# A change to a kernel

A Trainium2 kernel in Tile for eight cores. Each change is traced through the code before it is run; then its result is given, and at the end why.

## The inputs

From the reference program:

~~~python
D_MODEL = 2048
BATCH = 1
SEQ = 512
DEPTH = 1
HEAD_DIM = 64
A_HEADS = 16
A_KV_HEADS = 2
WINDOW = 128
BLOCK = 128
B_HEADS = 16
KV_RANK = 256
IDX_HEADS = 16
IDX_DIM = 64
TOPK_MAX = 256
NUM_BUCKETS = 32
MAX_DISTANCE = 128
D_FF = 5632
CONV_WIDTH = 3
EPS = 1e-6
NEG_INF = -1e30
IDX_SCALE = IDX_DIM ** -0.5 * IDX_HEADS ** -0.5
MIX_WIDTH = (A_HEADS + B_HEADS) * HEAD_DIM
A_Q = A_HEADS * HEAD_DIM
A_KV = A_KV_HEADS * HEAD_DIM
B_Q = B_HEADS * HEAD_DIM
I_Q = IDX_HEADS * IDX_DIM
IN_WIDTH = A_Q + 2 * A_KV + B_Q + KV_RANK + I_Q + IDX_DIM + IDX_HEADS
SPLIT_POINTS = (
    A_Q,
    A_Q + A_KV,
    A_Q + 2 * A_KV,
    A_Q + 2 * A_KV + B_Q,
    A_Q + 2 * A_KV + B_Q + KV_RANK,
    A_Q + 2 * A_KV + B_Q + KV_RANK + I_Q,
    A_Q + 2 * A_KV + B_Q + KV_RANK + I_Q + IDX_DIM,
)
kernel_name = "hymba_swa_dsa_convffn_adaln"
_drawn_inputs = setup_float32
def setup_float32(seed: int = 0) -> dict:
    key = jax.random.key(0)
    ks = jax.random.split(key, 20)
    f32 = jnp.float32
    nrm = lambda k, shape, s: jax.random.normal(k, shape, f32) * s
    return {
        "x": nrm(ks[0], (BATCH, SEQ, D_MODEL), 1.0),
        "c": nrm(ks[1], (BATCH, D_MODEL), 1.0),
        "w_mod": nrm(ks[2], (DEPTH, D_MODEL, 6 * D_MODEL), D_MODEL ** -0.5),
        "b_mod": nrm(ks[3], (DEPTH, 6 * D_MODEL), 0.02),
        "norm_attn": 1.0 + nrm(ks[4], (DEPTH, D_MODEL), 0.02),
        "w_in": nrm(ks[5], (DEPTH, D_MODEL, IN_WIDTH), D_MODEL ** -0.5),
        "attn_sinks": nrm(ks[6], (DEPTH, A_HEADS), 0.5),
        "kv_norm": 1.0 + nrm(ks[7], (DEPTH, KV_RANK), 0.02),
        "w_uk": nrm(ks[8], (DEPTH, B_HEADS, KV_RANK, HEAD_DIM), KV_RANK ** -0.5),
        "w_uv": nrm(ks[9], (DEPTH, B_HEADS, KV_RANK, HEAD_DIM), KV_RANK ** -0.5),
        "rel_bias": nrm(ks[10], (NUM_BUCKETS, A_HEADS + B_HEADS), 0.3),
        "w_out": nrm(ks[11], (DEPTH, MIX_WIDTH, D_MODEL), MIX_WIDTH ** -0.5),
        "norm_ffn": 1.0 + nrm(ks[12], (DEPTH, D_MODEL), 0.02),
        "w_up": nrm(ks[13], (DEPTH, D_MODEL, 2 * D_FF), D_MODEL ** -0.5),
        "conv_w": nrm(ks[14], (DEPTH, CONV_WIDTH, D_FF), CONV_WIDTH ** -0.5),
        "conv_b": nrm(ks[15], (DEPTH, D_FF), 0.02),
        "w_down": nrm(ks[16], (DEPTH, D_FF, D_MODEL), D_FF ** -0.5),
        "norm_final": 1.0 + nrm(ks[17], (D_MODEL,), 0.02),
    }
def setup_float32(seed=0):
    import zlib
    import numpy as np
    out = dict(_drawn_inputs(seed))
    spreads = {}
    factors = {'norm_attn': 5.738,
     'attn_sinks': 38.955,
     'kv_norm': 8.0,
     'norm_ffn': 4.123,
     'conv_b': 6.907,
     'norm_final': 8.224}
    for name, (base, spread) in spreads.items():
        noise = np.random.default_rng([zlib.crc32(name.encode()), seed]).standard_normal(out[name].shape)
        drawn = base * np.exp(spread * noise) if base else spread * noise
        out[name] = __import__('jax').numpy.asarray(drawn.astype(out[name].dtype))
    for name, factor in factors.items():
        out[name] = (out[name] * factor).astype(out[name].dtype)
    return out
def setup_inputs():
    return {k: jnp.asarray(v).astype(jnp.bfloat16) for k, v in setup_float32(0).items()}
~~~

## The kernel

This version passes the check below. Parts that the changes do not touch are left out, as marked.

~~~python
import math
import numpy as np
import ml_dtypes
import concourse.bass as bass
from concourse import mybir
F32 = mybir.dt.float32
F32R = mybir.dt.float32r
BF = mybir.dt.bfloat16
OP = mybir.AluOpType
AF = mybir.ActivationFunctionType
AX = mybir.AxisListType
G8 = [list(range(8))]
NEG = -1e30
NBF = ml_dtypes.bfloat16
# ... lines 15 to 22 left out
def kernel(tc, ins, outs):
    nc = tc.nc
    pe, act, dve, pool_e, sync = nc.tensor, nc.scalar, nc.vector, nc.gpsimd, nc.sync
    pid = nc.sync.partition_id()
# ... lines 27 to 51 left out
    c_oneh = nc.inline_tensor(oneh.astype(NBF), name="c_oneh")
    c_aug = nc.inline_tensor(aug.astype(NBF), name="c_aug")
    c_cm = nc.inline_tensor(cm.astype(NBF), name="c_cm")
    gscr = nc.dram_tensor("gscr", [4, 640], BF)
    w_mod, w_in = ins["w_mod"][0], ins["w_in"][0]
    x_d = ins["x"][0]
    win_v = w_in.rearrange("(k p) c -> p k c", p=128)
    wmod_v = w_mod.rearrange("(k p) c -> p k c", p=128)
    Pc = tc.sbuf_pool(name="persist", bufs=1)
    P = Pc.__enter__()
    PSc = tc.psum_pool(name="ps", bufs=1)
    PS = PSc.__enter__()
    I32 = mybir.dt.int32
    def rsqrt_ops(v, w, tag, put):
# ... lines 66 to 71 left out
        put(lambda: dve.tensor_scalar(out=yy.bitcast(I32), in0=tt.bitcast(I32), scalar1=-1, scalar2=0x5F3759DF, op0=OP.mult, op1=OP.add))
        put(lambda: dve.tensor_scalar(out=hh_, in0=v, scalar1=-0.5, scalar2=None, op0=OP.mult))
        for it in range(3):
            put(lambda: dve.tensor_tensor(out=tt, in0=yy, in1=yy, op=OP.mult))
            put(lambda: dve.tensor_tensor(out=tt, in0=tt, in1=hh_, op=OP.mult))
            put(lambda it=it: dve.scalar_tensor_tensor(out=(v if it == 2 else yy), in0=tt, scalar=1.5, in1=yy, op0=OP.add, op1=OP.mult))
    def rsqrt(v, w, tag):
        rsqrt_ops(v, w, tag, lambda f: f())
    def psA(name, shape=(128, 512), dt=F32):
        return PS.tile(list(shape), dt, name=name, tag="A", bufs=4)
    def psB(name, shape=(128, 512), dt=F32):
        return PS.tile(list(shape), dt, name=name, tag="B", bufs=2)
    def psX(name, shape=(128, 512), dt=F32):
        return PS.tile(list(shape), dt, name=name, tag="X", bufs=2)
# ... lines 86 to 99 left out
    rel = P.tile([34, 4], BF, name="rel")
    xown = P.tile([128, 4, 256], BF, name="xown")
    bst = P.tile([128, 4, 512], BF, name="bst")
    rst = P.tile([128, 4], F32, name="rst")
# ... lines 104 to 106 left out
    wt = P.tile([128, 16], F32, name="wt")
# ... lines 108 to 111 left out
    thr = P.tile([128, 1], F32, name="thr")
    snk = P.tile([128, 2], F32, name="snk")
    mid_c = tc.sbuf_pool(name="mid", bufs=1)
    M = mid_c.__enter__()
    kia = M.tile([128, 8, 2, 64], BF, name="kia")
    qr = M.tile([128, 2, 8, 64], BF, name="qr")
    cka = M.tile([128, 8, 2, 64], F32R, name="cka")
    mka = M.tile([128, 8, 256], BF, name="mka")
# ... lines 120 to 126 stand in the diff
    wqi = E.tile([128, 16, 128], BF, name="wqi")
    wkw = E.tile([128, 16, 80], BF, name="wkw")
    qih = E.tile([128, 16, 128], BF, name="qih")
    qil = E.tile([128, 16, 128], BF, name="qil")
    kwh = E.tile([128, 16, 80], BF, name="kwh")
    kwl = E.tile([128, 16, 80], BF, name="kwl")
    gj = E.tile([128, 128], F32, name="gj")
    wms = [E.tile([128, 16, 256], BF, name="wm%d" % s_) for s_ in range(2)]
    xT = E.tile([128, 16, 512], BF, name="xT")
    xTr = E.tile([128, 16, 512], F32R, name="xTr")
    xo = E.tile([128, 16, 2, 64], BF, name="xo")
    xor_ = E.tile([128, 16, 64], F32R, name="xor_")
# ... lines 139 to 145 stand in the diff
    qs = E.tile([128, 2, 8, 64], BF, name="qs")
    kf = E.tile([128, 64], F32, name="kf")
    S = E.tile([128, 256], F32, name="S")
    cand = E.tile([128, 128], F32, name="cand")
# ... lines 150 to 156 stand in the diff
    def seg_load(dst, s_):
        sync.dma_start(out=dst, in_=wmod_v[:, :, bass.ds(pid * 256 + s_ * 2048, 256)])
    def gate(dst, src):
        pool_e.tensor_copy(out=dst, in_=src)
    def matvec(wt_, s_):
        mp = psX("mp", (128, 2, 2))
        for q in range(2):
            for k in range(16):
                pe.matmul(mp[:, q, :], lhsT=wt_[:, k, q * 128:(q + 1) * 128], rhs=csl[:, k, :], start=(k == 0), stop=(k == 15))
        tmp = P.tile([128, 2], F32, name="mvt%d" % s_)
        dve.tensor_tensor(out=tmp[:], in0=mp[:, :, 0], in1=vec1[:, s_ * 2:2 + s_ * 2], op=OP.add)
        dve.tensor_tensor(out=mod[:, s_ * 2:s_ * 2 + 2], in0=tmp[:], in1=mp[:, :, 1], op=OP.add)
    def biascol(raw, lo_, n_, name, dup=False, scale=1.0):
        mp = psX("bp", (128, 2))
        for d in range(2 if dup else 1):
            for k in range(16):
                pe.matmul(mp[d * 64:d * 64 + n_, :], lhsT=raw[:, k, lo_:lo_ + n_], rhs=shl[:, k, :], start=(k == 0), stop=(k == 15))
        t0 = P.tile([128, 1], F32, name=name + "0")
        t = P.tile([128, 1], F32, name=name)
        act.activation(out=t0[:], in_=mp[:, 0:1], func=AF.Copy, scale=scale)
        act.activation(out=t[:], in_=mp[:, 1:2], func=AF.Identity, scale=scale, bias=t0[:])
        return t
    def biasrow(raw, lo_, n_, name):
        mp = psX("br", (2, n_))
        for k in range(16):
            pe.matmul(mp[:], lhsT=shl[:, k, :], rhs=raw[:, k, lo_:lo_ + n_], start=(k == 0), stop=(k == 15))
        t0 = P.tile([2, n_], F32, name=name + "0")
        act.copy(out=t0[:], in_=mp[:])
        mb = psX("brb", (128, n_))
        pe.matmul(mb[:], lhsT=onesf[0:2, :], rhs=t0[:], start=True, stop=True)
        t = P.tile([128, n_], F32, name=name)
        act.copy(out=t[:], in_=mb[:])
        return t
    def rowbc(col, name, ntile, w):
        bp_ = psX("rb", (128, ntile * w))
        dg = E.tile([128, ntile, w], F32, name=name + "d", tag="rbd%d" % ntile, bufs=1)
        for n in range(ntile):
            dve.tensor_scalar(out=dg[0:w, n, :], in0=identf[0:w, 0:w], scalar1=col[0:w, n:n + 1], scalar2=None, op0=OP.mult)
        for n in range(ntile):
            pe.matmul(bp_[:, n * w:(n + 1) * w], lhsT=onesf[0:w, :], rhs=dg[0:w, n, :], start=True, stop=True)
        t = E.tile([128, ntile * w], F32, name=name, tag="rbt%d" % ntile, bufs=1)
        act.copy(out=t[:], in_=bp_[:])
        return t
    def wftile(name, dt=F32R):
        return E.tile([128, 16, 128], dt, name=name, tag="wf", bufs=3)
    sched = tc.manual_schedule()
    sched.__enter__()
    act.dma_start(out=cst[:], in_=ins["c"][0].rearrange("(k p) -> k p", p=128))
    act.dma_start(out=cb[:], in_=c_bf[:, :])
    act.dma_start(out=stg1[12:28, :], in_=ins["norm_attn"][0].rearrange("(k p) -> k p", p=128))
    act.dma_start(out=stg1[30:32, :], in_=ins["kv_norm"][0].rearrange("(q p) -> q p", p=128))
    act.dma_start(out=stg1[0:12, :], in_=ins["b_mod"][0].rearrange("(s q p) -> s q p", s=6, p=128)[:, bass.ds(pida * 2, 2), :])
    act.dma_start(out=stg1[28:30, :], in_=ins["norm_ffn"][0].rearrange("(q p) -> q p", p=128)[bass.ds(pida * 2, 2), :])
    act.dma_start(out=wqi[:], in_=win_v[:, :, bass.ds(pida * 128 + 2560, 128)])
# ... lines 211 to 215 left out
    cp = psB("cp", (128, 16), BF)
# ... lines 217 to 222 left out
    warm = psA("warm")
# ... lines 224 to 226 left out
    vp1 = psB("vp1", (128, 32), BF)
    vec1 = P.tile([128, 32], F32, name="vec1")
    mp1 = psX("mp", (128, 2, 2))
    mp0 = psX("mp", (128, 2, 2))
# ... lines 231 to 236 left out
    for s_, mp_ in ((1, mp1), (0, mp0)):
        tmp = P.tile([128, 2], F32, name="mvt%d" % s_)
        dve.tensor_tensor(out=tmp[:], in0=mp_[:, :, 0], in1=vec1[:, s_ * 2:2 + s_ * 2], op=OP.add)
        dve.tensor_tensor(out=mod[:, s_ * 2:s_ * 2 + 2], in0=tmp[:], in1=mp_[:, :, 1], op=OP.add)
# ... lines 241 to 243 left out
    with tc.collective(replica_groups=G8, shared_outs=[m1a[:]], sems=1) as cc:
        inc = cc.remote_dma_broadcast_einops(m1a[:], m1s[:], remote_sem=cc.sems[0], repeat="R p f -> S p R f")
        cc.wait_inc(cc.sems[0], inc, acquire=[m1a[:]])
    def x_load(q):
        sync.dma_start(out=xs[:, :, q * 512:(q + 1) * 512], in_=x_v[:, :, q * 512:(q + 1) * 512])
    gate(wkw[0:1, 0, 0:1], m1s[0:1, 0:1])
    x_load(0)
    sync.dma_start(out=wkw[:], in_=win_v[:, :, 3584:3664])
# ... lines 252 to 254 left out
    sync.dma_start(out=cmask[:], in_=c_cm[bass.ds(pid, 1), :, :].rearrange("c p f -> (c p) f"))
    sync.dma_start(out=wka[:], in_=win_v[:, :, bass.ds(kvh * 64 + 1024, 64)])
    sync.dma_start(out=wva[:], in_=win_v[:, :, bass.ds(kvh * 64 + 1152, 64)])
    for rt in range(2):
        sync.dma_start(out=wuk[:, rt], in_=ins["w_uk"][0].rearrange("h (rt p) d -> rt p h d", p=128)[rt][:, bass.ds(pid * 2, 2), :])
        sync.dma_start(out=wuv[:, rt], in_=ins["w_uv"][0].rearrange("h (rt p) d -> rt p h d", p=128)[rt][:, bass.ds(pid * 2, 2), :])
    sync.dma_start(out=sinkb[:], in_=ins["attn_sinks"][0:1, bass.ds(pid * 2, 2)].to_broadcast([128, 2]))
    av = P.tile([128, 16], F32, name="av")
    shl = P.tile([128, 16, 2], BF, name="shl")
    avb = av[:].unsqueeze(2)
    dve.scalar_tensor_tensor(out=av[:].rearrange("p (r m) -> p r m", m=2), in0=m1a[:, :, 2:4], scalar=1.0, in1=vec1[:, 12:28].rearrange("p (r m) -> p r m", m=2), op0=OP.add, op1=OP.mult)
# ... lines 266 to 268 left out
    qif, kwf = wftile("qif", F32), wftile("kwf", F32)
    halves = [slice(0, 8), slice(8, 16)]
    for ks in halves:
        dve.tensor_tensor(out=qif[:, ks, :], in0=wqi[:, ks, :], in1=avb[:, ks].to_broadcast([128, 8, 128]), op=OP.mult)
        act.copy(out=qih[:, ks, :], in_=qif[:, ks, :])
# ... lines 274 to 276 left out
    bqi = biascol(wqi, 0, 128, "bqi")
    def xT_block(q):
        for h_ in range(2):
            xp = psA("xp", (128, 2, 512), BF)
# ... lines 281 to 285 left out
            if h_ == 0:
                act.copy(out=xT[:, ks, :], in_=xp[:])
            else:
                dve.tensor_copy(out=xT[:, ks, :], in_=xp[:])
        ks = slice(q * 4, q * 4 + 4)
        for d in range(2):
            v = xT[:, ks, :].rearrange("p k (n t) -> p k n t", n=4)[:, :, :, bass.ds(pidp * 16, 16)]
            pool_e.tensor_copy(out=xo[:, ks, d, :].rearrange("p k (n i) -> p k n i", n=4), in_=v)
    qip = psA("qip")
    def qi_block(q):
        for k in range(q * 4, q * 4 + 4):
            pe.matmul(qip[:], lhsT=qih[:, k, :], rhs=xT[:, k, :], start=(k == 0), stop=False)
            pe.matmul(qip[:], lhsT=qil[:, k, :], rhs=xT[:, k, :], start=False, stop=(k == 15))
    def x_sq(q, n, on_act):
        xi = xs[:, n, q * 512:(q + 1) * 512]
        if on_act:
            act.activation(out=junk_a, in_=xi, func=AF.Square, accum_out=ssqp[:, n, q:q + 1])
        else:
            dve.scalar_tensor_tensor(out=junk_d, in0=xi, scalar=1.0, in1=xi, op0=OP.mult, op1=OP.mult, accum_out=ssqp[:, n, q:q + 1])
    xT_block(0)
    for ks in halves:
        pool_e.tensor_tensor(out=kwf[:, ks, 0:80], in0=wkw[:, ks, :], in1=avb[:, ks].to_broadcast([128, 8, 80]), op=OP.mult)
    for n in range(4):
        x_sq(0, n, n < 2)
    bki = biascol(wkw, 0, 64, "bki", dup=True)
    xT_block(1)
    qi_block(0)
    for ks in halves:
        act.copy(out=kwh[:, ks, :], in_=kwf[:, ks, 0:80])
        pool_e.tensor_tensor(out=kwl[:, ks, :], in0=kwf[:, ks, 0:80], in1=kwh[:, ks, :], op=OP.subtract)
# ... lines 316 to 324 left out
        x_sq(3, n, n < 2)
    gr = psB("gr", (128, 128))
    for k in range(16):
        l = xo[:, k].rearrange("p d t -> p (d t)")
        pe.matmul(gr[:], lhsT=l, rhs=l, start=(k == 0), stop=(k == 15))
    qi_block(3)
    pool_e.tensor_tensor(out=wvs[:], in0=wva[:], in1=avb.to_broadcast([128, 16, 64]), op=OP.mult)
    wq3 = M.tile([128, 8192], BF, name="wq3", tag="oga", bufs=1)
# ... lines 333 to 341 stand in the diff
    dve.tensor_reduce(out=st5[:, 0:4], in_=ssqp[:], axis=AX.X, op=OP.add)
    dve.tensor_copy(out=st5[:, 4:5], in_=stdo[:])
    dve.tensor_scalar(out=st5[:], in0=st5[:], scalar1=1.0 / 2048, scalar2=1e-6, op0=OP.mult, op1=OP.add)
    dve.tensor_copy(out=rs5[:], in_=st5[:])
    rsqrt(rs5[:], 5, "x")
# ... lines 347 to 356 stand in the diff
    qf = E.tile([128, 512], F32, name="qf", tag="pj", bufs=1)
    dve.scalar_tensor_tensor(out=qf[:], in0=stdB[:], scalar=bqi[:], in1=qip[:], op0=OP.mult, op1=OP.add)
# ... lines 359 to 364 stand in the diff
            for d in range(2):
                pe.matmul(kip[d * 64:(d + 1) * 64, :], lhsT=w_[:, k, 0:64], rhs=xo[:, k, 0, :], start=(k == 0 and w_ is kwh), stop=(k == 15 and w_ is kwl))
    dve.tensor_tensor(out=kf[:], in0=kip[:], in1=rBo[:], op=OP.mult)
    dve.tensor_scalar(out=kf[:], in0=kf[:], scalar1=bki[:], scalar2=None, op0=OP.add)
    dve.tensor_copy(out=kis[:, 0, :], in_=kf[:])
    dve.tensor_tensor(out=kis[:, 1, :], in0=kf[:], in1=kis[:, 0, :], op=OP.subtract)
    dve.tensor_tensor(out=qsv[:, 1], in0=qfv, in1=qsv[:, 0], op=OP.subtract)
    with tc.collective(replica_groups=G8, shared_outs=[qr[:], kia[:]], sems=2) as cc:
        inc2 = cc.remote_dma_broadcast_einops(kia[:], kis[:], remote_sem=cc.sems[1], repeat="R p b t -> S p R b t")
# ... lines 374 to 394 stand in the diff
    sync.dma_start(out=bst[:], in_=src)
    sync.dma_start(out=xown[:], in_=x_v[:, :, bass.ds(pid * 256, 256)])
    sync.dma_start(out=nfin[:], in_=ins["norm_final"][bass.ds(pid * 256, 256)].unsqueeze(0).to_broadcast([128, 256]))
    for w in range(3):
        sync.dma_start(out=stg[w * 6:w * 6 + 5, :], in_=ins["conv_w"][0][w, bass.ds(pid * 704, 640)].rearrange("(j p) -> j p", p=128))
# ... lines 400 to 412 stand in the diff
        pool_e.tensor_tensor(out=wcf[rt][:], in0=wckv[:, :, rt * 128:(rt + 1) * 128], in1=avb.to_broadcast([128, 16, 128]), op=OP.mult)
    wc_scale(0)
# ... lines 415 to 421 stand in the diff
        for r2 in range(2):
            R = rp * 2 + r2
            for ti, (qx, kx) in enumerate(((0, 0), (1, 0), (0, 1))):
                for g in range(2):
                    for j in range(2):
# ... lines 427 to 442 stand in the diff
        act.copy(out=t1[:], in_=pp[:])
        pool_e.tensor_tensor(out=t2[:], in0=t1[:], in1=rstB[:], op=OP.mult)
        o = M.tile([128, 512], F32R, name=name, tag=name, bufs=1)
        act.activation(out=o[:], in_=t2[:], func=AF.Identity, bias=b_[:], scale=scale)
        return o
    sel = {"r": 0}
    fill = []
    def fillers(n_):
        for _ in range(min(n_, len(fill))):
            fill.pop(0)()
    def select(n_, per=0):
        for r in range(sel["r"], sel["r"] + n_):
            cur = S if r == 0 else wk
            dve.max(out=cand[:, r * 8:(r + 1) * 8], in_=cur[:])
            fillers(per)
            if r < 15:
# ... lines 459 to 483 stand in the diff
        sps = [psA("sA%d" % j, (128, 256)) for j in range(2)]
        for j in range(2):
            o = sps[j][:, 0:nk]
            pe.matmul(o, lhsT=qaT[j * 64:(j + 1) * 64, n * 128:(n + 1) * 128], rhs=kaT[j * 64:(j + 1) * 64, kb0 * 128:kb0 * 128 + nk], start=True, stop=False)
            pe.matmul(o, lhsT=rident, rhs=bst[:, j, 512 - nk:512], start=False, stop=True)
        sw[n] = dict(sps=sps, kb0=kb0, nk=nk)
    def swa_max(n):
        d = sw[n]
        sps, nk = d["sps"], d["nk"]
        d["nm"] = nm = P.tile([128, 2], F32, name="nmA", tag="nmA", bufs=4)
        for j in range(2):
            dve.tensor_reduce(out=nm[:, j:j + 1], in_=sps[j][:, 0:nk], axis=AX.X, op=OP.max)
    def swa_soft(n):
        d = sw[n]
        sps, nk, nm = d["sps"], d["nk"], d["nm"]
        den, es = [P.tile([128, 2], F32, name=x + "A", tag=x + "A", bufs=4) for x in ("den", "es")]
        for j in range(2):
            pool_e.tensor_scalar(out=nm[:, j:j + 1], in0=nm[:, j:j + 1], scalar1=snk[:, j:j + 1], scalar2=-1.0, op0=OP.max, op1=OP.mult)
        pr = M.tile([128, 2, 256], BF, name="prA", tag="prA", bufs=2)
        for j in range(2):
            act.activation(out=pr[:, j, 0:nk], in_=sps[j][:, 0:nk], func=AF.Exp, bias=nm[:, j:j + 1], accum_out=den[:, j:j + 1])
        for j in range(2):
            act.activation(out=es[:, j:j + 1], in_=snk[:, j:j + 1], func=AF.Exp, bias=nm[:, j:j + 1])
        pool_e.tensor_tensor(out=den[:], in0=den[:], in1=es[:], op=OP.add)
        pool_e.tensor_tensor(out=den[:], in0=den[:], in1=mone[:], op=OP.pow)
        for j in range(2):
            pool_e.tensor_scalar(out=pr[:, j, 0:nk], in0=pr[:, j, 0:nk], scalar1=den[:, j:j + 1], scalar2=None, op0=OP.mult)
        d["pr"] = pr
    oap = psB("oap")
    def swa_pv(n):
        d = sw[n]
        pr, kb0, nb = d["pr"], d["kb0"], d["nk"] // 128
        tpp = psB("tpA", (128, 2, 2, 128), BF)
        for j in range(2):
            for b in range(nb):
                pe.transpose(tpp[:, j, b, :], pr[:, j, b * 128:(b + 1) * 128], ident)
        pt = M.tile([128, 2, 2, 128], BF, name="ptA", tag="ptA", bufs=2)
        act.copy(out=pt[:, :, 0:nb, :], in_=tpp[:, :, 0:nb, :])
# ... lines 522 to 542 stand in the diff
        fill.append(lambda rt=rt: dve.scalar_tensor_tensor(out=kcs[:, rt, :], in0=ckf[:, rt, :], scalar=vec1[:, 30 + rt:31 + rt], in1=crs[:], op0=OP.mult, op1=OP.mult))
    swa_max(0)
    select(1, 1)
# ... lines 546 to 570 stand in the diff
    dve.tensor_reduce(out=thr[:], in_=mx, axis=AX.X, op=OP.min)
# ... lines 572 to 582 stand in the diff
    late_c = tc.sbuf_pool(name="late", bufs=1, reuse_waits="tile")
    L = late_c.__enter__()
    wus = [L.tile([128, 8, 1408], BF, name="wu0")]
    actl = L.tile([128, 2, 8, 512], BF, name="actl")
    wo = L.tile([128, 16, 256], BF, name="wo")
    wus.append(L.tile([128, 8, 1408], BF, name="wu1"))
    wd = L.tile([128, 6, 8, 256], BF, name="wd")
    h2t = L.tile([128, 8256], BF, name="h2t")
    h2a = h2t[:, 0:8192].rearrange("p (m r t) -> p m r t", m=2, r=8)
    wup_v = ins["w_up"][0].rearrange("(r m p) c -> p m r c", m=2, p=128)
    wdn_v = ins["w_down"][0].rearrange("(r f) c -> r f c", r=8)
    def wu_load(m_, h_):
        w = wus[m_]
        if h_ == 0:
            sync.dma_start(out=w[:, :, 0:704], in_=wup_v[:, m_, :, bass.ds(pid * 704, 704)])
            sync.dma_start(out=w[:, :, 704:768], in_=wup_v[:, m_, :, bass.ds(pid * 704 + 5632 + 640, 64)])
        else:
            sync.dma_start(out=w[:, :, 768:1408], in_=wup_v[:, m_, :, bass.ds(pid * 704 + 5632, 640)])
# ... lines 601 to 607 left out
    vp = psX("vp", (128, 24), BF)
    pe.transpose(vp[:], stg[:], ident[0:24, 0:24])
    vec = P.tile([128, 24], F32, name="vec")
    act.copy(out=vec[:], in_=vp[:])
    gate(wo[0:1, 0, 0:1], mka[0:1, 0, 0:1])
    sync.dma_start(out=wo[:], in_=ins["w_out"][0].rearrange("(k p) c -> p k c", p=128)[:, :, bass.ds(pid * 256, 256)])
    seg_load(segv[0], 4)
    ccv = cka[:].rearrange("p r b (n i) -> p b n r i", n=4)
    wukr = L.tile([128, 2, 128], F32R, name="wukr")
    pool_e.tensor_copy(out=wukr[:], in_=wuk[:].rearrange("p r h d -> p r (h d)"))
    kBT = L.tile([128, 512], F32R, name="kBT", tag="kBT", bufs=1)
    kbp = psA("kbp")
    for rt in range(2):
        pe.matmul(kbp[:], lhsT=wukr[:, rt, :], rhs=ccv[:, rt], start=(rt == 0), stop=(rt == 1))
    act.copy(out=kBT[:], in_=kbp[:])
    vbp = psA("vbp")
    cnat = L.tile([128, 2, 512], BF, name="cnat", tag="cnat", bufs=1)
    for rt in range(2):
        pool_e.tensor_copy(out=cnat[:, rt, :].rearrange("p (n r i) -> p n r i", n=4, r=8), in_=ccv[:, rt])
    for n in range(4):
        for rt in range(2):
            pe.matmul(vbp[:, n * 128:(n + 1) * 128], lhsT=cnat[:, rt, n * 128:(n + 1) * 128], rhs=wuv[:, rt].rearrange("p h d -> p (h d)"), start=(rt == 0), stop=(rt == 1))
    vB = L.tile([128, 4, 128], BF, name="vB")
    act.copy(out=vB[:], in_=vbp[:].rearrange("p (n d) -> p n d", n=4))
    sched.__exit__(None, None, None)
# ... lines 633 to 639 stand in the diff
    s2v = sh2a[:].rearrange("p r m -> p m r")
    pool_e.tensor_copy(out=shl2[:, :, :, 0], in_=s2v)
    pool_e.tensor_tensor(out=shl2[:, :, :, 1], in0=s2v, in1=shl2[:, :, :, 0], op=OP.subtract)
    matvec(segv[0], 4)
    a2 = P.tile([128, 2], F32, name="a2")
    pool_e.tensor_scalar(out=a2[:], in0=mod[:, 8:10], scalar1=1.0, scalar2=None, op0=OP.add)
    pool_e.tensor_tensor(out=a2[:], in0=a2[:], in1=vec1[:, 28:30], op=OP.mult)
    xoT = P.tile([128, 2, 512], BF, name="xoT")
    xtp = psB("xtp", (128, 2, 512), BF)
# ... lines 649 to 651 left out
    act.copy(out=xoT[:], in_=xtp[:])
    mix = [psX("mix%d" % m_) for m_ in range(2)]
    obp = psB("obp")
    def attnB(n):
        nk = (n + 1) * 128
        for j in range(2):
            sp = psA("sB")
# ... lines 659 to 661 left out
            for g in range((nk + 255) // 256 if n else 0):
                wd_ = min(256, nk - g * 256)
                pe.matmul(sp[:, g * 256:g * 256 + wd_], lhsT=ident, rhs=mka[:, g * 4 + n, 0:wd_], start=False, stop=(g * 256 + wd_ == nk))
            nm = P.tile([128, 1], F32, name="nmB", tag="nmB", bufs=4)
            den = P.tile([128, 1], F32, name="denB", tag="denB", bufs=4)
            dve.tensor_reduce(out=nm[:], in_=o, axis=AX.X, op=OP.max, negate=True)
            pr = L.tile([128, 512], BF, name="prB", tag="prB", bufs=4)
            act.activation(out=pr[:, 0:nk], in_=o, func=AF.Exp, bias=nm[:], accum_out=den[:])
            dve.reciprocal(out=den[:], in_=den[:])
            dve.tensor_scalar(out=pr[:, 0:nk], in0=pr[:, 0:nk], scalar1=den[:], scalar2=None, op0=OP.mult)
            tpp = psB("tpB", (128, 4, 128), BF)
            for b in range(n + 1):
                pe.transpose(tpp[:, b, :], pr[:, b * 128:(b + 1) * 128], ident)
            pt = L.tile([128, 4, 128], BF, name="ptB", tag="ptB", bufs=3)
            if j == 0:
                act.copy(out=pt[:, 0:n + 1, :], in_=tpp[:, 0:n + 1, :])
            else:
                dve.tensor_copy(out=pt[:, 0:n + 1, :], in_=tpp[:, 0:n + 1, :])
            for b in range(n + 1):
                pe.matmul(obp[j * 64:(j + 1) * 64, n * 128:(n + 1) * 128], lhsT=vB[:, b, j * 64:(j + 1) * 64], rhs=pt[:, b, :], start=(b == 0), stop=(b == n))
    attnB(0)
    for m_ in range(2):
        for R in range(8):
            pe.matmul(mix[m_][:], lhsT=wo[:, R, m_ * 128:(m_ + 1) * 128], rhs=oga[:, 0, R, :], start=(R == 0), stop=False)
    attnB(3)
# ... lines 687 to 693 stand in the diff
    wu_load(1, 0)
    UPJ = [5, 0, 1, 2, 3, 4]
    def biasup(m_):
        bup = psB("bup", (128, 11, 2))
        for t_ in range(11):
            for k in range(8):
                pe.matmul(bup[:, t_, :], lhsT=wus[m_][:, k, t_ * 128:(t_ + 1) * 128], rhs=shl2[:, m_, k, :], start=(k == 0), stop=(k == 7))
        t = P.tile([128, 11], F32, name="bu%d" % m_)
        act.copy(out=t[:], in_=bup[:, :, 0])
        dve.tensor_tensor(out=t[:], in0=t[:], in1=bup[:, :, 1], op=OP.add)
# ... lines 704 to 706 left out
    y1 = L.tile([128, 2, 512], BF, name="y1", tag="cnat", bufs=1)
    sq = L.tile([128, 2, 512], F32R, name="sq", tag="sq", bufs=1)
    for m_ in range(2):
        for R in range(8):
            pe.matmul(mix[m_][:], lhsT=wo[:, 8 + R, m_ * 128:(m_ + 1) * 128], rhs=oga[:, 1, R, :], start=False, stop=(R == 7))
        dve.scalar_tensor_tensor(out=x1[:, m_, :], in0=mix[m_][:], scalar=mod[:, 4 + m_:5 + m_], in1=xoT[:, m_, :], op0=OP.mult, op1=OP.add)
        act.activation(out=y1[:, m_, :], in_=x1[:, m_, :], func=AF.Copy, scale=a2[:, m_:m_ + 1])
        with tc.collective(replica_groups=G8, shared_outs=[h2a[:, m_]], sems=1) as cc:
            inc = cc.remote_dma_broadcast_einops(h2a[:, m_], y1[:, m_, :], remote_sem=cc.sems[0], repeat="R p f -> S p R f")
            cc.wait_inc(cc.sems[0], inc, acquire=[h2a[:, m_]])
        act.activation(out=sq[:, m_, :], in_=x1[:, m_, :], func=AF.Square)
    sqr = psB("sqr", (1, 512))
# ... lines 719 to 721 left out
    act.copy(out=sqw[:], in_=sqr[:])
    sqp = psB("sqp", (128, 4))
# ... lines 724 to 728 left out
    with tc.collective(replica_groups=G8, shared_outs=[ssa[:]], sems=1) as cc:
        inc = cc.remote_dma_broadcast_einops(ssa[:], sqs[:], remote_sem=cc.sems[0], repeat="R p f -> S p R f")
        cc.wait_inc(cc.sems[0], inc, acquire=[ssa[:]])
    gate(wus[1][0:1, 0, 768:769], y1[0:1, 0, 0:1])
    wu_load(1, 1)
    gate(wd[0:1, 0, 0, 0:1], h2a[0:1, 1, 0, 0:1])
    for j in UPJ:
        w_ = 128 if j < 5 else 64
        sync.dma_start(out=wd[0:w_, j], in_=wdn_v[:, j * 128:j * 128 + w_, bass.ds(pid * 256, 256)].rearrange("r p c -> p r c"))
    seg_load(segv[1], 5)
    matvec(segv[1], 5)
    actm = M.tile([128, 2, 8, 512], BF, name="actm", tag="oga", bufs=1)
    slots = [actl[:, 0], actl[:, 1], actm[:, 0], actm[:, 1]]
    acta = {j: slots[i % 4] for i, j in enumerate(UPJ)}
    yp = [(psB if n < 2 else psX)("yp%d" % n, (128, 256)) for n in range(4)]
# ... lines 744 to 747 left out
    def up_half(t_, m_):
        if m_ == 0:
            ups[t_] = psA("up")
        for R in range(8):
            pe.matmul(ups[t_][:], lhsT=wus[m_][:, R, t_ * 128:(t_ + 1) * 128], rhs=h2a[:, m_, R, :], start=(m_ == 0 and R == 0), stop=(m_ == 1 and R == 7))
    first4 = [5, 0, 6, 1]
    for t_ in first4:
        up_half(t_, 0)
    rs2t = P.tile([128, 4], F32, name="rs2t")
    dve.tensor_reduce(out=rs2t[:], in_=ssa[:].rearrange("p r n -> p n r"), axis=AX.X, op=OP.add)
    dve.tensor_scalar(out=rs2t[:], in0=rs2t[:], scalar1=1.0 / 2048, scalar2=1e-6, op0=OP.mult, op1=OP.add)
    rsqrt(rs2t[:], 4, "2")
    rs2p = psB("rs2p")
    rs2d = L.tile([128, 4, 128], F32, name="rs2d", tag="kBT", bufs=1)
# ... lines 762 to 765 left out
    act.copy(out=rs2[:], in_=rs2p[:])
    x1t = L.tile([128, 4, 256], F32, name="x1t")
    for n2 in range(2):
        xp1 = psB("xp1", (128, 2, 256))
# ... lines 770 to 773 left out
        act.copy(out=x1t[:, n2 * 2:n2 * 2 + 2, :], in_=xp1[:])
    bu = biasup(1)
    dve.tensor_tensor(out=bu[:], in0=bu[:], in1=bu0[:], op=OP.add)
    c2 = P.tile([128, 6], F32, name="c2")
    ee = P.tile([128, 6, 2], F32, name="ee")
    pool_e.tensor_tensor(out=ee[:, :, 1], in0=bu[:, 0:6], in1=vec[:, 0:6], op=OP.mult)
    pool_e.tensor_tensor(out=c2[:], in0=bu[:, 0:6], in1=vec[:, 6:12], op=OP.mult)
    pool_e.tensor_tensor(out=ee[:, :, 0], in0=ee[:, :, 1], in1=c2[:], op=OP.add)
    pool_e.tensor_tensor(out=c2[:], in0=bu[:, 0:6], in1=vec[:, 12:18], op=OP.mult)
    pool_e.tensor_tensor(out=c2[:], in0=c2[:], in1=ee[:, :, 0], op=OP.add)
    pool_e.tensor_tensor(out=c2[:], in0=c2[:], in1=vec[:, 18:24], op=OP.add)
    for t_ in first4:
        up_half(t_, 1)
    g2d = L.tile([128, 2, 128], F32, name="g2d")
    g2p = psB("g2p", (128, 256))
    for m_ in range(2):
        pool_e.tensor_scalar(out=g2d[:, m_, :], in0=identf, scalar1=mod[:, 10 + m_:11 + m_], scalar2=None, op0=OP.mult)
        pe.matmul(g2p[:, m_ * 128:(m_ + 1) * 128], lhsT=onesf[:], rhs=g2d[:, m_, :], start=True, stop=True)
    g2b = L.tile([128, 256], F32, name="g2b")
    act.copy(out=g2b[:], in_=g2p[:])
    for ji, j in enumerate(UPJ):
        w_ = 128 if j < 5 else 64
        for t_ in ((j, j + 6) if j < 5 else (5,)):
            if t_ not in first4:
                up_half(t_, 0)
                up_half(t_, 1)
# ... lines 800 to 804 left out
        t1 = M.tile([128, 512], F32, name="t1", tag="relt%d" % (ji % 2), bufs=1)
        dve.tensor_tensor(out=t1[:], in0=ups[j][:], in1=rs2[:], op=OP.mult)
        cw = [vec[0:w_, i * 6 + j:i * 6 + j + 1] for i in range(3)]
        cv = M.tile([128, 512], F32, name="cv", tag=("qaT", "kaT")[ji % 2], bufs=1)
        act.activation(out=cv[0:w_, :], in_=t1[0:w_, :], func=AF.Identity, scale=cw[2], bias=c2[0:w_, j:j + 1])
        dve.scalar_tensor_tensor(out=cv[0:w_, 1:512], in0=t1[0:w_, 0:511], scalar=cw[1], in1=cv[0:w_, 1:512], op0=OP.mult, op1=OP.add)
        dve.scalar_tensor_tensor(out=cv[0:w_, 2:512], in0=t1[0:w_, 0:510], scalar=cw[0], in1=cv[0:w_, 2:512], op0=OP.mult, op1=OP.add)
        dve.tensor_tensor(out=cv[0:w_, 0:2], in0=cv[0:w_, 0:2], in1=ee[0:w_, j, :], op=OP.subtract)
        act.activation(out=cv[0:w_, :], in_=cv[0:w_, :], func=AF.Silu)
        asd = M.tile([128, 512], BF, name="asd", tag="prA", bufs=2)
        if j < 5:
            t2 = M.tile([128, 512], F32, name="t2", tag="qbT", bufs=1)
            dve.tensor_tensor(out=t2[:], in0=ups[j + 6][:], in1=rs2[:], op=OP.mult)
            dve.scalar_tensor_tensor(out=asd[:], in0=t2[:], scalar=bu[:, 6 + j:7 + j], in1=cv[:], op0=OP.add, op1=OP.mult)
        else:
            g64 = M.tile([64, 512], F32, name="g64", tag="qbT", bufs=1)
            act.activation(out=g64[:], in_=t1[64:128, :], func=AF.Identity, bias=bu[64:128, 5:6])
            dve.tensor_tensor(out=asd[0:64, :], in0=cv[0:64, :], in1=g64[:], op=OP.mult)
        dst = acta[j][0:w_]
        with tc.collective(replica_groups=G8, shared_outs=[dst], sems=1) as cc:
            inc = cc.remote_dma_broadcast_einops(dst, asd[0:w_, :], remote_sem=cc.sems[0], repeat="R p f -> S p R f")
            cc.wait_inc(cc.sems[0], inc, acquire=[dst])
    x2 = L.tile([128, 4, 256], F32, name="x2", tag="sq", bufs=1)
# ... lines 828 to 831 left out
    for n in range(4):
# ... lines 833 to 841 left out
        dve.tensor_tensor(out=x2[:, n, :], in0=x2[:, n, :], in1=x1t[:, n, :], op=OP.add)
        act.activation(out=fj[:], in_=x2[:, n, :], func=AF.Square, accum_out=fo[:, n, 128:129])
        dve.tensor_tensor(out=fo[:, n, 0:128].bitcast(BF), in0=x2[:, n, :], in1=nfin[:], op=OP.mult)
        with tc.collective(replica_groups=G8, shared_outs=[fa[:, n]], sems=1) as cc:
            inc = cc.remote_dma_broadcast_einops(fa[:, n], fo[:, n, :], remote_sem=cc.sems[0], repeat="R p c -> S p R c")
            cc.wait_inc(cc.sems[0], inc, acquire=[fa[:, n]])
        f = frs[:, n:n + 1]
        dve.tensor_reduce(out=f, in_=fa[:, n, :, 128:129].rearrange("p r o -> p o r"), axis=AX.X, op=OP.add)
# ... lines 850 to 859 left out
~~~

## The check

Each version is built for the chip and then run in the instruction-level simulator with its race detector on. The run must end, and the outputs must be finite and agree with the reference within bounds. A version can fail by a data race, a semaphore race, a deadlock, NaN or inf, wrong values, a read of memory that it has not written, or a refusal by the build. The simulator fills memory that was never written with NaN and refuses most reads of bytes that still belong to an earlier tile. Tile gives a tile its slot at its first write; tiles of one tag take their slots in the order in which the code first writes them, while other ready work may be reordered; a deadlock over slots is found when the kernel is built. The race detector takes semaphore waits and drains, with what follows from them, as order. Queue order serves between TensorE's matmuls and transposes, except in the row-tile case below; on another engine it does not order a compute instruction's write after an earlier compute instruction's read, whatever the distance. It also counts as data races, when nothing orders them, two engines on one PSUM bank and 32-partition quadrant, reads included; two matmuls from different row tiles of one tiling mode into one bank and quadrant; and two Pool instructions in which different Q7 cores both read or both write the same 16 partitions, the cores being counted from each operand's start partition. A wait on an engine's compute instruction covers its earlier compute instructions. Most reads of SBUF or PSUM bytes last written under another tensor's name are refused, padding included.

## Change 1, to the kernel above

~~~diff
--- before.py
+++ after.py
@@ -120,7 +120,7 @@
     va = M.tile([128, 4, 64], BF, name="va")
     oT = [M.tile([128, 512], BF, name="oT%d" % a_) for a_ in range(2)]
     rel_t = [M.tile([128, 2, 256], F32, name="relt%d" % i, tag="relt%d" % i, bufs=1) for i in range(2)]
-    junk_a, junk_d = (t_[:].rearrange("p a b -> p (a b)").bitcast(BF)[:, 0:512] for t_ in rel_t)
+    junk_a, junk_d = (t_[:].rearrange("p a b -> p (a b)").bitcast(BF)[:, 0:512] for t_ in rel_t[:2])
     early_c = tc.sbuf_pool(name="early", bufs=1)
     E = early_c.__enter__()
     xs = M.tile([128, 4, 2048], BF, name="xs", tag="oga", bufs=1)
@@ -139,7 +139,8 @@
     wka = E.tile([128, 16, 64], BF, name="wka")
     wva = E.tile([128, 16, 64], BF, name="wva")
     wvs = E.tile([128, 16, 64], BF, name="wvs")
-    vaf = E.tile([128, 4, 64], F32, name="vaf")
+    vaf = E.tile([128, 2, 64], F32, name="vaf")
+    vaf2 = E.tile([128, 4, 64], F32, name="vaf2")
     cmask = E.tile([128, 256], BF, name="cmask")
     onehs = E.tile([34, 640], BF, name="onehs")
     gs = E.tile([4, 640], BF, name="gs")
@@ -150,7 +151,7 @@
     wk = E.tile([128, 256], F32, name="wk")
     mx = wk[:, 0:128]
     ckf = E.tile([128, 2, 64], F32, name="ckf")
-    cq, cks = vaf[:, 0:2, :], vaf[:, 2:4, :]
+    cq, cks = gj[:].rearrange("p (a b) -> p a b", a=2), vaf[:]
     ssqp = P.tile([128, 4, 4], F32, name="ssqp")
     x_v = x_d.rearrange("(n p) d -> p n d", p=128)
     kvh = pid // 4
@@ -333,9 +334,13 @@
     wckv = wq3[:, 0:4096].rearrange("p (k c) -> p k c", c=256)
     wqa = wq3[:, 4096:6144].rearrange("p (k c) -> p k c", c=128)
     wqb = wq3[:, 6144:8192].rearrange("p (k c) -> p k c", c=128)
+    sync.dma_start(out=onehs[:], in_=c_oneh[:, :])
+    sync.dma_start(out=rel[32:34, :], in_=c_aug[:, :])
+    for a in range(2):
+        sync.dma_start(out=rel[0:32, a * 2:a * 2 + 2], in_=ins["rel_bias"][:, bass.ds(pid * 2 + 16 * a, 2)])
     sync.dma_start(out=wqa, in_=win_v[:, :, bass.ds(pid * 128, 128)])
     sync.dma_start(out=wckv, in_=win_v[:, :, 2304:2560])
-    sync.dma_start(out=wqb, in_=win_v[:, :, bass.ds(pid * 128 + 1280, 128)])
+    dve.tensor_copy(out=xTr[:, 0:4, :], in_=xT[:, 0:4, :])
     dve.scalar_tensor_tensor(out=gj[:], in0=gr[:], scalar=1.0, in1=identf, op0=OP.mult, op1=OP.mult, accum_out=stdo[:])
     st5 = P.tile([128, 5], F32, name="st5")
     rs5 = P.tile([128, 5], F32, name="rs5")
@@ -347,10 +352,11 @@
     dve.tensor_tensor(out=st5[:], in0=st5[:], in1=rs5[:], op=OP.mult)
     rst, std, rsto, stdo = rs5[:, 0:4], st5[:, 0:4], rs5[:, 4:5], st5[:, 4:5]
     wkaf = wftile("wkaf")
-    for k in range(12):
+    for k in range(16):
         act.activation(out=wkaf[:, k, :].rearrange("p (d c) -> p d c", d=2), in_=wka[:, k, :].unsqueeze(1).to_broadcast([128, 2, 64]), func=AF.Copy, scale=av[:, k:k + 1])
     stdB = rowbc(std, "stdB", 4, 128)
     rBo = rowbc(rsto, "rBo", 1, 64)
+    dve.tensor_copy(out=xTr[:, 4:8, :], in_=xT[:, 4:8, :])
     for k_ in (2, 3):
         pool_e.tensor_copy(out=xTr[:, k_ * 4:k_ * 4 + 4, :], in_=xT[:, k_ * 4:k_ * 4 + 4, :])
     pool_e.tensor_copy(out=xor_[:], in_=xo[:, :, 0, :])
@@ -359,6 +365,9 @@
     qsv = qs[:].rearrange("p x s (n i) -> p x n s i", n=4)
     qfv = qf[:].rearrange("p (n s i) -> p n s i", n=4, s=8)
     act.copy(out=qsv[:, 0], in_=qfv)
+    gp, gp2 = psX("gp", (4, 512)), psX("gp2", (4, 128))
+    pe.matmul(gp[:], lhsT=rel[:], rhs=onehs[:, 0:512], start=True, stop=True)
+    pe.matmul(gp2[:], lhsT=rel[:], rhs=onehs[:, 512:640], start=True, stop=True)
     kip = psB("kip", (128, 64))
     for k in range(16):
         for w_ in (kwh, kwl):
@@ -374,21 +383,16 @@
         inc = cc.remote_dma_broadcast_einops(qr[:], qs[:], remote_sem=cc.sems[0], rearrange="R p x S t -> S p x R t")
         cc.wait_inc(cc.sems[1], inc2, acquire=[kia[:]])
         cc.wait_inc(cc.sems[0], inc, acquire=[qr[:]])
-    sync.dma_start(out=onehs[:], in_=c_oneh[:, :])
-    sync.dma_start(out=rel[32:34, :], in_=c_aug[:, :])
-    for a in range(2):
-        sync.dma_start(out=rel[0:32, a * 2:a * 2 + 2], in_=ins["rel_bias"][:, bass.ds(pid * 2 + 16 * a, 2)])
     bwi = biasrow(wkw, 64, 16, "bwi")
     wip = psB("wip", (128, 16))
     for k in range(16):
         for w_ in (kwh, kwl):
             pe.matmul(wip[:], lhsT=xo[:, k].rearrange("p d t -> p (d t)"), rhs=w_[:, k, 64:80], start=(k == 0 and w_ is kwh), stop=(k == 15 and w_ is kwl))
     dve.scalar_tensor_tensor(out=wt[:], in0=bwi[:], scalar=stdo, in1=wip[:], op0=OP.mult, op1=OP.add)
-    gp, gp2 = psX("gp", (4, 512)), psX("gp2", (4, 128))
-    pe.matmul(gp[:], lhsT=rel[:], rhs=onehs[:, 0:512], start=True, stop=True)
-    pe.matmul(gp2[:], lhsT=rel[:], rhs=onehs[:, 512:640], start=True, stop=True)
     act.copy(out=gs[:, 0:512], in_=gp[:])
     act.copy(out=gs[:, 512:640], in_=gp2[:])
+    gate(wq3[0:1, 6144:6145], qs[0:1, 1, 0, 0:1])
+    sync.dma_start(out=wqb, in_=win_v[:, :, bass.ds(pid * 128 + 1280, 128)])
     sync.dma_start(out=gscr[:, :], in_=gs[:])
     base = gscr[:, :]
     src = bass.AP(base.tensor, 0, [[1, 128], [640, 4], [1, 512]])
@@ -400,13 +404,9 @@
         sync.dma_start(out=stg[w * 6 + 5:w * 6 + 6, 0:64], in_=ins["conv_w"][0][w:w + 1, bass.ds(pid * 704 + 640, 64)])
     sync.dma_start(out=stg[18:23, :], in_=ins["conv_b"][0][bass.ds(pid * 704, 640)].rearrange("(j p) -> j p", p=128))
     sync.dma_start(out=stg[23:24, 0:64], in_=ins["conv_b"][0:1, bass.ds(pid * 704 + 640, 64)])
-    for k in range(12, 16):
-        act.activation(out=wkaf[:, k, :].rearrange("p (d c) -> p d c", d=2), in_=wka[:, k, :].unsqueeze(1).to_broadcast([128, 2, 64]), func=AF.Copy, scale=av[:, k:k + 1])
-    rstB = rowbc(rst, "rstB", 4, 128)
-    for k_ in (0, 1):
-        dve.tensor_copy(out=xTr[:, k_ * 4:k_ * 4 + 4, :], in_=xT[:, k_ * 4:k_ * 4 + 4, :])
     wqaf = wftile("wqaf")
-    pool_e.tensor_tensor(out=wqaf[:], in0=wqa, in1=avb.to_broadcast([128, 16, 128]), op=OP.mult)
+    for k in range(16):
+        act.activation(out=wqaf[:, k, :], in_=wqa[:, k, :], func=AF.Copy, scale=av[:, k:k + 1])
     wcf = []
     def wc_scale(rt):
         wcf.append(wftile("wcf%d" % rt))
@@ -415,7 +415,15 @@
     pool_e.tensor_copy(out=snk[:], in_=sinkb[:])
     mone = P.tile([128, 2], F32, name="mone")
     pool_e.memset(mone[:], -1.0)
+    def proj(wf):
+        pp = psA("pp")
+        for k in range(16):
+            pe.matmul(pp[:], lhsT=wf[:, k, :], rhs=xTr[:, k, :], start=(k == 0), stop=(k == 15))
+        return pp
+    kap = proj(wkaf)
+    wc_scale(1)
     kcv = kia[:].rearrange("p r b (n i) -> p b n r i", n=4)
+    rel_t += [E.tile([128, 2, 256], F32, name="relx%d" % i, tag=("pj", "pk")[i], bufs=1) for i in range(2)]
     first = True
     for rp in range(4):
         sps = [psA("sp%d" % j, (128, 2, 256)) for j in range(2)]
@@ -427,16 +435,12 @@
                         pe.matmul(sps[j][g * 64:(g + 1) * 64, r2, :], lhsT=qr[j * 64:(j + 1) * 64, qx, R, :],
                                   rhs=kcv[j * 64:(j + 1) * 64, kx, 2 * g:2 * g + 2], start=(ti == 0), stop=(ti == 2))
         for j in range(2):
-            act.activation(out=rel_t[j][:], in_=sps[j][:], func=AF.Relu)
+            rt_ = rel_t[(rp % 2) * 2 + j]
+            act.activation(out=rt_[:], in_=sps[j][:], func=AF.Relu)
             for r2 in range(2):
                 h = (rp * 2 + r2) * 2 + j
-                dve.scalar_tensor_tensor(out=S[:], in0=rel_t[j][:, r2, :], scalar=wt[:, h:h + 1], in1=(cmask[:] if first else S[:]), op0=OP.mult, op1=OP.add)
+                dve.scalar_tensor_tensor(out=S[:], in0=rt_[:, r2, :], scalar=wt[:, h:h + 1], in1=(cmask[:] if first else S[:]), op0=OP.mult, op1=OP.add)
                 first = False
-    def proj(wf):
-        pp = psA("pp")
-        for k in range(16):
-            pe.matmul(pp[:], lhsT=wf[:, k, :], rhs=xTr[:, k, :], start=(k == 0), stop=(k == 15))
-        return pp
     def proj_out(pp, b_, name, scale):
         t1 = E.tile([128, 512], F32, name=name + "1", tag="pj", bufs=1)
         t2 = E.tile([128, 512], F32, name=name + "2", tag="pk", bufs=1)
@@ -459,25 +463,24 @@
                 dve.match_replace(out=wk[:], in_to_replace=cand[:, r * 8:(r + 1) * 8], in_values=cur[:], imm_value=-3e38)
                 fillers(per)
         sel["r"] += n_
+    rstB = rowbc(rst, "rstB", 4, 128)
     select(6)
-    kap = proj(wkaf)
     bka = biascol(wka, 0, 64, "bka", dup=True)
     kaT = proj_out(kap, bka, "kaT", 1.0)
-    wc_scale(1)
     bqa = biascol(wqa, 0, 128, "bqa", scale=0.125)
     qap = proj(wqaf)
     qaT = proj_out(qap, bqa, "qaT", 0.125)
-    bva = biasrow(wva, 0, 64, "bva")
-    vap = psB("vap", (128, 4, 64))
-    for n in range(4):
+    bck = [biascol(wckv, rt * 128, 128, "bck%d" % rt) for rt in range(2)]
+    ckp = psX("ckp", (128, 2, 64))
+    for rt in range(2):
         for k in range(16):
-            pe.matmul(vap[:, n, :], lhsT=xT[:, k, n * 128:(n + 1) * 128], rhs=wvs[:, k, :], start=(k == 0), stop=(k == 15))
-    for n in range(4):
-        act.activation(out=vaf[:, n, :], in_=vap[:, n, :], func=AF.Copy, scale=rst[:, n:n + 1])
-    pool_e.tensor_tensor(out=va[:], in0=vaf[:], in1=bva[:].unsqueeze(1).to_broadcast([128, 4, 64]), op=OP.add)
-    wqbf = wftile("wqbf")
-    pool_e.tensor_tensor(out=wqbf[:], in0=wqb, in1=avb.to_broadcast([128, 16, 128]), op=OP.mult)
-    bck = [biascol(wckv, rt * 128, 128, "bck%d" % rt) for rt in range(2)]
+            pe.matmul(ckp[:, rt, :], lhsT=wcf[rt][:, k, :], rhs=xor_[:, k, :], start=(k == 0), stop=(k == 15))
+    for rt in range(2):
+        act.copy(out=cq[:, rt, :], in_=ckp[:, rt, :])
+        pool_e.tensor_tensor(out=ckf[:, rt, :], in0=cq[:, rt, :], in1=rBo[:], op=OP.mult)
+    for rt in range(2):
+        act.activation(out=ckf[:, rt, :], in_=ckf[:, rt, :], func=AF.Identity, bias=bck[rt][:])
+        act.activation(out=cks[:, rt, :], in_=ckf[:, rt, :], func=AF.Square)
     sw = {}
     def swa_logits(n):
         kb0, nk = max(n - 1, 0), (256 if n else 128)
@@ -522,21 +525,18 @@
         for j in range(2):
             for b in range(nb):
                 pe.matmul(oap[j * 64:(j + 1) * 64, n * 128:(n + 1) * 128], lhsT=va[:, kb0 + b, :], rhs=pt[:, j, b, :], start=(b == 0), stop=(b == nb - 1))
-    ckp = psX("ckp", (128, 2, 64))
-    for rt in range(2):
-        for k in range(16):
-            pe.matmul(ckp[:, rt, :], lhsT=wcf[rt][:, k, :], rhs=xor_[:, k, :], start=(k == 0), stop=(k == 15))
-    for rt in range(2):
-        act.copy(out=cq[:, rt, :], in_=ckp[:, rt, :])
-        pool_e.tensor_tensor(out=ckf[:, rt, :], in0=cq[:, rt, :], in1=rBo[:], op=OP.mult)
-        act.activation(out=ckf[:, rt, :], in_=ckf[:, rt, :], func=AF.Identity, bias=bck[rt][:])
-        act.activation(out=cks[:, rt, :], in_=ckf[:, rt, :], func=AF.Square)
     csp = psX("csp", (128, 64))
     for rt in range(2):
         pe.matmul(csp[:], lhsT=onesf[:], rhs=cks[:, rt, :], start=(rt == 0), stop=(rt == 1))
     swa_logits(0)
     swa_logits(1)
-    select(3)
+    wqbf = wftile("wqbf")
+    pool_e.tensor_tensor(out=wqbf[:], in0=wqb, in1=avb.to_broadcast([128, 16, 128]), op=OP.mult)
+    bva = biasrow(wva, 0, 64, "bva")
+    vap = psX("vap", (128, 4, 64))
+    for n in range(4):
+        for k in range(16):
+            pe.matmul(vap[:, n, :], lhsT=xT[:, k, n * 128:(n + 1) * 128], rhs=wvs[:, k, :], start=(k == 0), stop=(k == 15))
     fill.append(lambda: dve.tensor_scalar(out=crs[:], in0=csp[:], scalar1=1.0 / 256, scalar2=1e-6, op0=OP.mult, op1=OP.add))
     rsqrt_ops(crs[:], 64, "c", fill.append)
     for rt in range(2):
@@ -546,25 +546,28 @@
     swa_max(1)
     swa_soft(0)
     swa_soft(1)
+    for n in range(4):
+        act.activation(out=vaf2[:, n, :], in_=vap[:, n, :], func=AF.Copy, scale=rst[:, n:n + 1])
+    pool_e.tensor_tensor(out=va[:], in0=vaf2[:], in1=bva[:].unsqueeze(1).to_broadcast([128, 4, 64]), op=OP.add)
     bqb = biascol(wqb, 0, 128, "bqb", scale=0.125)
+    swa_logits(2)
     qbp = proj(wqbf)
     swa_pv(0)
-    swa_logits(2)
     swa_pv(1)
     select(3, 2)
     fillers(99)
-    with tc.collective(replica_groups=G8, shared_outs=[cka[:]], sems=1) as cc:
+    with tc.collective(replica_groups=G8, shared_outs=[cka[:]], sems=1, stream="c") as cc:
         inc = cc.remote_dma_broadcast_einops(cka[:], kcs[:], remote_sem=cc.sems[0], repeat="R p b t -> S p R b t")
         cc.wait_inc(cc.sems[0], inc, acquire=[cka[:]])
     swa_max(2)
     swa_soft(2)
     qbT = proj_out(qbp, bqb, "qbT", 0.125)
     swa_logits(3)
-    select(1)
+    select(2)
     swa_max(3)
     swa_soft(3)
     swa_pv(2)
-    select(2)
+    select(4)
     mg = psX("mg", (128, 128))
     pe.matmul(mg[:], lhsT=swapf, rhs=cand[:, ::-1], start=True, stop=True)
     dve.tensor_tensor(out=mx, in0=cand[:], in1=mg[:], op=OP.max)
@@ -572,11 +575,11 @@
     dve.tensor_scalar(out=msk[:], in0=S[:], scalar1=thr[:], scalar2=NEG, op0=OP.is_lt, op1=OP.mult)
     swa_pv(3)
     act.copy(out=oT[0][:], in_=oap[:])
-    with tc.collective(replica_groups=G8, shared_outs=[mka[:]], sems=1) as cc:
+    with tc.collective(replica_groups=G8, shared_outs=[mka[:]], sems=1, stream="m") as cc:
         inc = cc.remote_dma_broadcast_einops(mka[:], msk[:], remote_sem=cc.sems[0], repeat="R (q i) f -> S (R i) q f", sizes={"q": 8, "i": 16})
         cc.wait_inc(cc.sems[0], inc, acquire=[mka[:]])
     oga = M.tile([128, 2, 8, 512], BF, name="oga", tag="oga", bufs=1)
-    with tc.collective(replica_groups=G8, shared_outs=[oga[:, 0]], sems=1) as cc:
+    with tc.collective(replica_groups=G8, shared_outs=[oga[:, 0]], sems=1, stream="o") as cc:
         inc = cc.remote_dma_broadcast_einops(oga[:, 0], oT[0][:], remote_sem=cc.sems[0], repeat="R p f -> S p R f")
         cc.wait_inc(cc.sems[0], inc, acquire=[oga[:, 0]])
     early_c.__exit__(None, None, None)
@@ -633,7 +636,7 @@
     sh2a = P.tile([128, 8, 2], F32, name="sh2a")
     m2s = P.tile([128, 2], F32, name="m2s")
     pool_e.tensor_copy(out=m2s[:], in_=mod[:, 6:8])
-    with tc.collective(replica_groups=G8, shared_outs=[sh2a[:]], sems=1) as cc:
+    with tc.collective(replica_groups=G8, shared_outs=[sh2a[:]], sems=1, stream="s") as cc:
         inc = cc.remote_dma_broadcast_einops(sh2a[:], m2s[:], remote_sem=cc.sems[0], repeat="R p f -> S p R f")
         cc.wait_inc(cc.sems[0], inc, acquire=[sh2a[:]])
     shl2 = P.tile([128, 2, 8, 2], BF, name="shl2")
@@ -687,7 +690,7 @@
     attnB(2)
     attnB(1)
     act.copy(out=oT[1][:], in_=obp[:])
-    with tc.collective(replica_groups=G8, shared_outs=[oga[:, 1]], sems=1) as cc:
+    with tc.collective(replica_groups=G8, shared_outs=[oga[:, 1]], sems=1, stream="o2") as cc:
         inc = cc.remote_dma_broadcast_einops(oga[:, 1], oT[1][:], remote_sem=cc.sems[0], repeat="R p f -> S p R f")
         cc.wait_inc(cc.sems[0], inc, acquire=[oga[:, 1]])
     gate(wus[1][0:1, 0, 0:1], oga[0:1, 1, 0, 0:1])
~~~

### Trace

1. The hunks in order.
- `junk_a, junk_d`: iterates `rel_t[:2]`.
- `vaf` shrinks to [128,2,64]; new `vaf2` [128,4,64]. `cq` becomes a view of `gj`, `cks` the whole of `vaf`.
- Loads of `onehs` and `rel` move ahead of the `wqa` load; the `wqb` load moves later, behind a new `gate`. The `xTr` copies of k 0..7 move earlier on VectorE.
- `wkaf` is scaled in one 16-trip loop.
- `gp`, `gp2` (PSUM tag X) and their two matmuls move before `kip`; their two `act.copy` reads stay after `wip`.
- `rstB` moves behind the score loop; `wqaf` scaling goes to ScalarE.
- `proj` is defined earlier, `kap` and `wc_scale(1)` precede the scores; two `relx` tiles use tags `pj`, `pk`.
- `ckp` moves earlier; `wqbf`, `bva`, `vap` later, with `vap` on tag X instead of B.
- `select` counts change; `swa_logits(2)` moves before `qbp`; five collectives gain `stream=`.

2. Junk views and `rel_t`. The unpacking consumes the generator at once, so the later `rel_t +=` does not touch it. The list then has four entries and `(rp % 2) * 2 + j` gives 0,1 at rp=0, 2,3 at rp=1, and 2,3 at rp=3. `relx0` shares `pj` with `qf`, whose last reads form `qs`, before the scores. `proj_out` takes `pj` and `pk` after rp=3. Each is 2048 bytes per partition, as `qf` is. No cycle arises there.

3. `vaf`, `vaf2`, `gj`. Is any value lost by the aliasing? `gj` is only the elementwise output beside `accum_out=stdo[:]`; nothing printed reads it later. `cq` is written by `act.copy(out=cq[:, rt, :], ...)` before Pool reads it. `cks` is written by Square for rt 0 and 1 before the `csp` matmuls. `vaf2` is written for n=0..3 before `va` is formed. Growth is 512 bytes per partition. Closed.

4. Early loads. `rel[32:34]` comes from `c_aug`, `rel[0:32]` from two column pairs, and `onehs` in full, all before `pe.matmul(gp[:], lhsT=rel[:], ...)`. Both operands are BF, and outputs of 512 and 128 fp32 columns fit a bank each. The `wqb` load follows the gate write to column 6144 of `wq3`, which its destination covers; `biascol(wqb...)` and `wqbf` read after it. The dependencies are visible through tile accesses.

5. Tag `wf`, three slots. First-write order is `qif`, `kwf`, `wkaf`, `wqaf`, `wcf0`, `wcf1`, `wqbf`. `wqaf` needs the release of `qif`, `wcf0` that of `kwf`; the readers of both are earlier. `wcf1` needs one more slot, and `kap = proj(wkaf)` is now issued before `wc_scale(1)`, so `wkaf` is released. `wqbf` comes after `qap` and the `ckp` matmuls. Closed.

6. Tag A, four slots. `kap` stays live through the scores, leaving three. At rp=0 two are used; at rp=1 the second tile waits for a Relu of rp=0, which ScalarE issues without needing anything from rp=1. Slots come from a free pool, so the long-lived `kap` blocks only its own slot. At `swa_logits(0)` and `(1)` four tiles are live, with `kap` and `qap` already read by `proj_out`. `swa_logits(2)` takes two after the soft steps, `qbp` a third; `qbp` is read before `swa_logits(3)` brings the count to four. Closed.

7. Tag X, two slots, in code order near `gp`. `stdB` and `rBo` each take one `rb` tile and each is read by `act.copy(out=t[:], in_=bp_[:])`. Then `gp` and `gp2` are both written:
`pe.matmul(gp[:], ...)` and `pe.matmul(gp2[:], ...)`. Both slots are now held.
The next tag X tile is `br`, in `bwi = biasrow(wkw, 64, 16, "bwi")`: `mp = psX("br", (2, n_))`, first written by the k=0 matmul. Between `gp2` and `br` the printed code has `kip` (tag B), the `kf`, `kis`, `qs` steps and a collective. None reads `gp` or `gp2`.

8. Which instruction frees a slot for `br`? Only
`act.copy(out=gs[:, 0:512], in_=gp[:])` and
`act.copy(out=gs[:, 512:640], in_=gp2[:])`. Both follow `wip` and the `wt` operation. In ScalarE code order, in front of them stand the copies inside `biasrow`: `act.copy(out=t0[:], in_=mp[:])` and `act.copy(out=t[:], in_=mb[:])`. The first reads `br`.
In code order the circle is: the `br` matmul waits for a release of `gp` or `gp2`; that release waits for the `gs` copies; those stand on the ScalarE queue behind the copy of `br`; that copy waits for the `br` matmul. The Trainium skill states that the ScalarE queue is strict FIFO, so issued in that order it cannot step over the blocked copy. Before the change, `bwi` finished with X before `gp` was written.

9. Could the builder hoist the `gs` copies? They depend only on the two matmuls, and a scheduler free to reorder ready work could place them ahead of the `br` copy. But this region lies between `sched = tc.manual_schedule()` with `sched.__enter__()` and `sched.__exit__`. The name, and the hand-placed `fillers(per)` between the steps of `select`, indicate that issue follows the code. The exact semantics of that context are not printed, so some doubt remains.

10. Tag X later. `ckp` is read before `csp` needs its successor. With `csp` live, `biasrow` for `bva` needs `br`, then `brb`; `br` is freed by its copy before `brb` is written, so one remaining slot serves. `vap` then takes the second. `csp` is read by a filler in `select(1, 1)` and `vap` by ScalarE before `bqb`, so this part closes.

11. Tag B. `vap` has left it, so `oap` and one `tpA` tile share two slots. `oap` lives until `oT[0]` is copied, and each `tpA` is freed by its copy to `pt`. Closed.

12. Selection. 6 + 1 + 3 + 2 + 4 = 16 rounds, matching 128 columns of `cand` and the `r < 15` guard. The filler that reads `csp` still follows its matmuls. `rstB` is written before the first `proj_out` reads it; `stdB`, sharing its tag, was last read for `qf`.

13. `wqaf` on ScalarE writes F32R with `scale=av[:, k:k + 1]` for k=0..15, the form `wkaf` already has, with the product equal to the Pool one. The `xTr` blocks 0,1 (VectorE) and 2,3 (Pool) are all written before `kap`. The effect of `stream=` is not printed; no fault follows from the visible lines.

14. Weighing. The space, value and initialisation checks close. The fault found is the slot circle on tag X: two live tiles in two slots, a third requested, and the reads that release them placed behind the reader of the third. With code order kept it is certain and is met when the kernel is built. The only escape is a builder that reorders ScalarE work inside the manual schedule. The forecast is a deadlock.

Verdict before the run: it deadlocks (chance of passing: 22 in 100).

### Result

The version deadlocked.

~~~text
concourse.bass_interp.DeadlockException: Deadlock detected!
Tile oga_1460 (needed by I-1818, InstRemoteDMABroadcastHostgenTriggerAnt from kernel.py::693) is waiting for a slot of tag 'oga' (without tag= or offset=, a tile's tag is its name) of pool 'mid' (bufs=1); all of that tag's slots are held by wq3_545.
Tile br_698 (needed by I-699, InstMatmult from kernel.py::183) is waiting for a slot of tag 'X' of pool 'ps' (bufs=2); all of that tag's slots are held by gp2_619, gp_618.
If the tiles on a line above must be live at the same time, raise bufs= for their tag or give some of them another tag.
Core 0, ins I-700, InstMatmult from kernel.py::183 deadlocked waiting for instruction I-699, InstMatmult from kernel.py::183 to start in instruction I-700
Core 0, ins I-701, InstMatmult from kernel.py::183 deadlocked waiting for instruction I-700, InstMatmult from kernel.py::183 to start in instruction I-701
Core 0, ins I-709, InstMatmult from kernel.py::183 deadlocked waiting for instruction I-708, InstMatmult from kernels/tile_own_2
~~~

## Trying a fix

Steps 7 and 8 found it: `br_698`, wanted by I-699, meets `gp_618` and `gp2_619` in both X slots. The `oga_1460` line likely follows, since readers of `wq3_545` stand after `bwi`. The repair reads `gp` and `gp2` before `bwi`, keeping their matmuls early.

~~~diff
--- before.py
+++ after.py
@@ -384,4 +384,6 @@
         cc.wait_inc(cc.sems[1], inc2, acquire=[kia[:]])
         cc.wait_inc(cc.sems[0], inc, acquire=[qr[:]])
+    act.copy(out=gs[:, 0:512], in_=gp[:])
+    act.copy(out=gs[:, 512:640], in_=gp2[:])
     bwi = biasrow(wkw, 64, 16, "bwi")
     wip = psB("wip", (128, 16))
@@ -390,6 +392,4 @@
             pe.matmul(wip[:], lhsT=xo[:, k].rearrange("p d t -> p (d t)"), rhs=w_[:, k, 64:80], start=(k == 0 and w_ is kwh), stop=(k == 15 and w_ is kwl))
     dve.scalar_tensor_tensor(out=wt[:], in0=bwi[:], scalar=stdo, in1=wip[:], op0=OP.mult, op1=OP.add)
-    act.copy(out=gs[:, 0:512], in_=gp[:])
-    act.copy(out=gs[:, 512:640], in_=gp2[:])
     gate(wq3[0:1, 6144:6145], qs[0:1, 1, 0, 0:1])
     sync.dma_start(out=wqb, in_=win_v[:, :, bass.ds(pid * 128 + 1280, 128)])
~~~

The two `gs` copies need only matmuls already issued, so both X slots are released before `br` and `brb` ask for them. No tile or byte is added, and `gscr` still loads from a finished `gs`. The later X sequence `csp`, `br`, `brb`, `vap`, `bp` closes with two slots. What remains is a fault that the deadlock hid, most likely around the separate streams of the two `oga` collectives, whose semantics are not printed. Chance of passing: 80 in 100.

The patched version passed the check.

The run confirms that reading `gp` and `gp2` before `bwi` removes the deadlock, and no fault in the collective streams showed; the patched version was not run on a chip. This cures the fault: the early `gp` matmuls stay, and only the two `gs` copies move ahead of the `biasrow` copies on ScalarE. Whether moving one copy would have sufficed was not tested, and no other printed place needs mending.

## Why change 1 failed

When all slots of a tag are held, a further tile waits until one of them is released, and that release may not stand behind work that needs the further tile. The rule comes from the slot limits together with the code order kept inside `tc.manual_schedule()`. In the kernel before the change, `bwi` had finished with tag X before `gp` was written.

On a chip. The build stops while the instructions are being ordered, so no program exists and nothing reaches a chip.

The trace in hindsight. The forecast was right, and by the right cause: steps 7 and 8 decided it. Step 6 is false where it says `swa_logits(3)` "brings the count to four": `swa_soft(2)` has already read the pair of n=2 and `proj_out` has read `qbp`, so only the new pair of tag A tiles is live. Its conclusion about tag A stands. Step 9 rested on a guess about `tc.manual_schedule()`; the result settles that the `gs` copies were not hoisted. The patched version keeps `stream=` and the `select` counts, so the count of step 12 stands, and the unprinted effect of `stream=` in step 13 raises no fault in the check.

To carry over. When the first write of a tile is moved earlier under a manual schedule, move its last reader too, or list every tile of that tag first written between the two and check that each gets a slot without waiting for a reader that stands behind its own use.
